# A change to a kernel

A Trainium2 kernel in raw Bass. Each change is traced through the code before it is run; then its result is given, and at the end why.

## The inputs

From the reference program:

~~~python
D_MODEL = 1024
BATCH = 1
SEQ = 256
DEPTH = 1
HEAD_DIM = 64
N_HEADS_FOX = 8
N_HEADS_MOBA = 8
FOX_WIDTH = N_HEADS_FOX * HEAD_DIM
MOBA_WIDTH = N_HEADS_MOBA * HEAD_DIM
MIX_WIDTH = FOX_WIDTH + MOBA_WIDTH
IN_WIDTH = 3 * FOX_WIDTH + 3 * MOBA_WIDTH + N_HEADS_FOX
Q_BLOCK = 128
MOBA_BLOCK = 256
MOBA_TOPK = 3
MOBA_Q_CHUNK = 64
NUM_BUCKETS = 32
MAX_DISTANCE = 128
N_EXPERTS = 32
TOP_K = 4
D_EXPERT = D_MODEL
SWIGLU_LIMIT = 7.0
SWIGLU_ALPHA = 1.702
EXPERT_ROW_BLOCK = 128
RMS_EPS = 1e-6
D_FF = 2816
F_GROUPS = 4
F_GROUP_CH = 128
F_WIDTH = F_GROUPS * F_GROUP_CH
DA_HEADS = 4
DA_HEAD_DIM = 64
DA_V_DIM = 2 * DA_HEAD_DIM
QK_WIDTH = DA_HEADS * 2 * DA_HEAD_DIM
V_WIDTH = DA_HEADS * DA_V_DIM
GATE_WIDTH = 2 * D_MODEL
IN_WIDTH_2 = F_WIDTH + 2 * QK_WIDTH + V_WIDTH + GATE_WIDTH
REL_BUCKETS = 32
REL_MAX_DIST = 128
NORM_EPS = 1e-6
SUBLN_EPS = 1e-5
_drawn_inputs = setup_inputs
def setup_inputs(seed=0):
    out = dict(first_inputs(seed))
    for name, value in second_inputs(seed + 1).items():
        if name != "x":
            out[name + "_2"] = value
    return out
def setup_inputs(seed=0):
    import zlib
    import numpy as np
    out = dict(_drawn_inputs(seed))
    spreads = {}
    factors = {'g_post_ffn': 3.39,
     'b_router': 2.841,
     'b_gate_up': 8.0,
     'b_down': 8.0,
     'ffn1_norm_2': 6.884,
     'mix_norm_2': 4.402,
     'lambda_q2_2': 37.52,
     'lambda_k2_2': 200.0,
     'subln_g_2': 179.325,
     'ffn2_norm_2': 29.562,
     'final_norm_2': 22.516,
     'rel_bias_2': 7.101,
     'lambda_k1_2': 4.118}
    for name, (base, spread) in spreads.items():
        noise = np.random.default_rng([zlib.crc32(name.encode()), seed]).standard_normal(out[name].shape)
        drawn = base * np.exp(spread * noise) if base else spread * noise
        out[name] = jnp.asarray(drawn.astype(out[name].dtype))
    for name, factor in factors.items():
        out[name] = (out[name] * factor).astype(out[name].dtype)
    return out
~~~

## The kernel

This version passes the check below. Parts that the changes do not touch are left out, as marked.

~~~python
import math
from contextlib import ExitStack
import concourse.bass as bass
import numpy as np
from concourse import mybir
F32 = mybir.dt.float32
F32R = mybir.dt.float32r
I32 = mybir.dt.int32
U32 = mybir.dt.uint32
ALU = mybir.AluOpType
ACT = mybir.ActivationFunctionType
AX = mybir.AxisListType.X
P = 128
T = 256
TT = T // P
D = 1024
KT = D // P
HALF = 512
DH = 64
NHEAD = 16
NE = 32
TOPK = 4
CH = 32
NCH = T // CH
INL = 3
QUARTERS = P // CH
QC = D // QUARTERS
# ... lines 28 to 33 left out
SLOTS = 4
SLAB = KT * D
# ... lines 36 to 47 left out
    for tt in range(TT):
# ... lines 49 to 61 left out
def two_blocks(nc, a, const1, const2, out):
    with ExitStack() as ctx:
        def sb(name, cols, parts=P, dt=F32):
            return ctx.enter_context(nc.sbuf_tensor(name, [parts, cols], dt))
# ... lines 66 to 70 left out
        def sem(name):
            if name not in sems:
                sems[name] = ctx.enter_context(nc.semaphore(name))
            return sems[name]
        PS = ctx.enter_context(nc.psum_tensor("PS", [P, 8, HALF], F32))
        ring = sb("ring", SLOTS * SLAB)
        ring_at = last_address(SLOTS * SLAB)
        X = sb("X", TT * D)[:, :].rearrange("p (t d) -> p t d", t=TT)
        XNf = sb("XN", TT * D)
        xn_at = last_address(TT * D)
        XN = XNf[:, :].rearrange("p (t d) -> p t d", t=TT)
        HTf = sb("HT", KT * T)
        ht_at = last_address(KT * T)
        HT = HTf[:, :].rearrange("p (k t) -> p k t", k=KT)
# ... lines 85 to 87 left out
        K1 = sb("ident", P)
        IOTA = sb("iota", P)
        ONES = sb("ones", P)
        VALS = sb("vals", 32 * 4)
        VC = sb("veccols", 104)
# ... lines 93 to 99 stand in the diff
            assert off + n <= ARENA_COLS
            v = arena[0:parts, off:off + n]
            if len(shape) == 2:
                v = v.rearrange("p (a b) -> p a b", a=shape[0])
            elif len(shape) == 3:
                v = v.rearrange("p (a b c) -> p a b c", a=shape[0], b=shape[1])
            return v
        ident = K1[:, :]
        ones = ONES[:, :]
        BIAS2 = area(0, 4, TT, T)
        GGF = area(2048, D)
        GGM = area(3072, D)
        SCORE_BANK = (0, 1, 5)
# ... lines 113 to 125 left out
        MR = [area(10240, D, parts=1), HTf[0:1, 0:D]]
        GB = HTf[:, D:D + 2 * QC].rearrange("p (a b) -> p a b", a=2)
        OH = area(4096, T, parts=NE)
        RB1 = area(4352, 8, parts=NE)
        VROWS = area(4480, P, parts=R_END)
        BK = area(12752, TT, T)
# ... lines 132 to 143 stand in the diff
        BKM = area(11776, TT * T)
        ESEL = [area(12288 + CH * j, CH) for j in range(2)]
        WR = area(5120, KT, NE)
        BRR = area(5376, NE, parts=1)
        BDN = area(4096, D, parts=NE)
        GTT = area(5440, T, parts=NE)
        LG = area(5696, TT, NE)
        MK = area(5760, TT, NE)
        RT = area(5824, TT, 64)
# ... lines 153 to 158 left out
        GS = area(4096, KT, T)
# ... lines 160 to 183 left out
        ADA, WIN, WOUT, MOE0 = [0, 1, 5, 6, 7, 8], [2, 3, 4], 9, 10
        FF1 = MOE0 + 3 * NE
# ... lines 186 to 188 left out
        slot_of, full_count, slab_before, uses, last_in = {}, {}, {}, [0] * SLOTS, [None] * SLOTS
# ... lines 190 to 203 left out
        def slab_view(g):
            s = slot_of[g]
            return ring[:, s * SLAB:(s + 1) * SLAB].rearrange("p (k n) -> p k n", k=KT)
# ... lines 207 to 238 left out
        def unit(kind, slab, n0, eng, op, dst, tt=0, gate_tile=None, gate=0, guard=0):
            made[eng] += 1
            u = dict(i=len(units), kind=kind, slab=slab, n0=n0, eng=eng, op=op, dst=dst, tt=tt, gate_tile=gate_tile,
                     gate=gate, guard=guard, ordinal=made[eng], pieces=[])
# ... lines 243 to 269 left out
        def ffn_units(base):
            used = [0] * KT
            for j in range(3):
                n = min(KT, FT - j * KT)
                gates = [unit("T", base + 2 * j, t * P, "A", "silu", GS[:, t, :], guard=used[t]) for t in range(n)]
# ... lines 275 to 297 left out
        release[WOUT] = (sem("wo_mm"), 1)
        for p, (slab, *_) in enumerate(pieces):
# ... lines 300 to 306 stand in the diff
        def before(e):
            return INL * e + 1
        def spare(e, c):
            return INL * (NE + 1) + 2 + (NCH - INL) * e + c - INL
        def spare_sel(e, c):
            return NE + 3 + (NCH - INL) * e + c - INL
        def to_spare(eng, counted):
            for s in counted:
                eng.wait_ge(sem(s), done(NE - 1))
                eng.sem_inc(sem(s), INL)
        def slab_wait(eng, g):
            eng.wait_ge(slot_full[slot_of[g]], full_count[g])
        def moe_slab_wait(eng, i, j):
            g = MOE0 + j
            eng.wait_ge(slot_full[g % SLOTS], i * 48 + full_count[g])
        def chunks(eng, count, e, body, counted):
            body(done(e, 0), 0)
            def level(c):
                if c == INL:
                    return
                with eng.If(count > CH * c):
                    body(done(e, c), c)
                    level(c + 1)
                with eng.Else():
                    for s in counted:
                        eng.wait_ge(s, done(e, c - 1))
# ... lines 333 to 342 stand in the diff
            return chunk.rearrange("p (i k) -> p k i", k=KT)
        def places(c):
            o = CH * (c % (GR // CH))
# ... lines 346 to 360 stand in the diff
            def expert_source(m, e):
# ... lines 362 to 368 stand in the diff
                    sp.wait_ge(sem("piece_mm"), PIECES0)
                elif g == WOUT2:
                    sp.wait_ge(sem("piece_mm"), down_done[0])
                elif prev is not None:
                    if MOE0 <= prev < FF1:
                        m = prev - MOE0
                        sp.wait_ge(expert_mm[m % 3], done(m // 3))
                    else:
# ... lines 377 to 383 stand in the diff
            with nc.allow_non_contiguous_dma(reason="a few small vectors"):
                small(VROWS[R_C:R_C + 8], a["c"].rearrange("o (k p) -> (o k) p", p=P), "vec_in")
                for r, n in ((R_GPM, "g_pre_mix"), (R_GPF, "g_pre_ffn"), (R_F1, "ffn1_norm_2"), (R_MN, "mix_norm_2"),
                             (R_F2, "ffn2_norm_2"), (R_ADA, "b_ada"), (R_SUB, "subln_g_2")):
                    v = a[n].rearrange("o (k p) -> (o k) p", p=P)
                    small(VROWS[r:r + v.shape[0]], v, "vec_in")
# ... lines 390 to 395 left out
                sp.wait_ge(*release[WOUT])
# ... lines 397 to 403 left out
            load(WOUT + SLOTS)
            with sp.Fori(0, NE // 4 - 1) as i:
                for j in range(12):
                    sp.wait_ge(expert_mm[j % 3], i * (4 * INL) + done(j // 3))
# ... lines 408 to 414 stand in the diff
                        for s in expert_mm:
                            sp.wait_ge(s, done(NE - 1))
# ... lines 417 to 423 stand in the diff
                    sp.dma_start(CS, const2[:, 0:4 * T].rearrange("p (t n) -> p t n", t=TT)).then_inc(sem("four_in"), 16)
                    sp.dma_start(CC, const2[:, 4 * T:5 * T].rearrange("p (a b) -> p a b", a=2)).then_inc(sem("four_in"), 16)
                    for j, n in enumerate(("lambda_q1_2", "lambda_k1_2", "lambda_q2_2", "lambda_k2_2")):
                        sp.dma_start(LAMR[:, j, :], a[n]).then_inc(sem("lam_in"), 16)
                load(g)
            for tt in range(TT):
                sp.wait_ge(sem("result_ready"), tt + 1)
                sp.dma_start(out[0, tt * P:(tt + 1) * P, :], XN[:, tt, :]).then_inc(sem("stored"), 16)
            sp.wait_ge(sem("stored"), 16 * TT)
        @block.gpsimd
        def _(pool):
            def load(dst, src, s):
                with nc.allow_non_contiguous_dma(reason="a few small vectors"):
                    pool.dma_start(dst, src).then_inc(sem(s), 16)
# ... lines 438 to 449 left out
            for n, (part, g) in enumerate(((2, "g_post_mix"), (5, "g_post_ffn"))):
# ... lines 451 to 455 left out
                for t in range(QUARTERS):
                    load(GB[CH * t:CH * t + 1, 0, :], a["b_ada"][:, part * D + t * QC:part * D + (t + 1) * QC], "gb_in")
                    load(GB[CH * t:CH * t + 1, 1, :], a[g][:, t * QC:(t + 1) * QC], "gb_in")
            pool.wait_ge(sem("wo_mm"), 1)
# ... lines 460 to 465 stand in the diff
                ins.then_inc(sem("pool_step"), 1)
# ... lines 467 to 486 left out
        def _(act):
            def load(dst, src, s):
                act.dma_start(dst, src).then_inc(sem(s), 16)
            load(IOTA[:, :], const1[:, C_IOTA:C_IOTA + P], "tri_in")
            load(TRI, const1[:, C_TRI:C_TRI + 2 * T].rearrange("p (t n) -> p t n", t=TT), "tri_in")
            def f(out_, in_, func=ACT.Copy, **kw):
                return nc.scalar.activation(out_, in_, func, **kw)
# ... lines 494 to 509 left out
            def copy_units(u0, u1):
                for u in units[u0:u1]:
# ... lines 512 to 514 left out
                        f(HH[:, u["dst"] % FT, :], u["gate_tile"]).then_inc(sem("hid_high"), 1)
                    if u["eng"] != "A":
                        continue
                    src = PS[:, u["i"] % 4, 0:(T if u["kind"] == "T" else HALF)]
# ... lines 519 to 526 left out
            def norm(k, scale, bias):
                for tt in range(TT):
# ... lines 529 to 532 left out
                    f(XN[:, tt, :], X[:, tt, :], ACT.Square, accum_out=ST[:, tt:tt + 1]).then_inc(sem("norm_ssq"), 1)
# ... lines 534 to 545 left out
                for n, kt in enumerate((2, 3, 6, 7)):
                    act.wait_ge(sem("norm_turned"), KT // 2 * k + kt // 2 + 1)
                    src = PS[:, kt // 2, (kt % 2) * T:(kt % 2 + 1) * T]
# ... lines 549 to 555 left out
                if k == 0:
                    for half in range(2):
                        act.wait_ge(sem("ht_A"), 2 * half + 2)
                        act.wait_ge(sem("ht_D"), 2 * half + 2)
                        ks = slice(half * KT // 2, (half + 1) * KT // 2)
                        f(HTH1[:, ks, :], HT[:, ks, :]).then_inc(sem("ht1_high"), 1)
            def post_norm(k):
# ... lines 563 to 569 stand in the diff
                    f(ST[:, 14 + tt:15 + tt], ST[:, 12 + tt:13 + tt], ACT.Sqrt).then_inc(sem("post_root"), 1)
# ... lines 571 to 578 left out
            for t in range(NHEAD + 2):
                if t < NHEAD:
# ... lines 581 to 585 left out
                    b, bank = t % 3, SCORE_BANK[t % 3]
# ... lines 587 to 600 left out
            for tt in range(TT):
                act.wait_ge(sem("router_max"), tt + 1)
                f(RT[:, tt, 16:20], RT[:, tt, 0:4], ACT.Exp, bias=RT[:, tt, 24:25],
                  accum_out=RT[:, tt, 25:26]).then_inc(sem("router_exp"), 1)
            for h in range(2):
                act.wait_ge(sem("htok_mm"), 3 + h)
                f(XN[:, 1, h * HALF:(h + 1) * HALF], PS[:, 2 + h, :]).then_inc(sem("htok_A"), 1)
            for s in ("sig", "sgt_sb", "y_A"):
                act.sem_inc(sem(s), 1)
            act.wait_ge(sem("routed"), 1)
            def gate(n, c):
# ... lines 612 to 640 stand in the diff
            split_until(down_done[0] + 2)
# ... lines 642 to 649 left out
            for t in range(8 + 2):
# ... lines 651 to 656 left out
                if t < 8:
# ... lines 658 to 664 left out
                    for c in range(2):
                        ins = f(PD[b][:, c, :], PS[:, b, c * T:(c + 1) * T], ACT.Exp,
                                bias=ST[:, 16 + 2 * b + c:17 + 2 * b + c],
# ... lines 668 to 684 left out
        def _(pe):
            mm = nc.tensor.matmul
# ... lines 687 to 804 left out
            for t in range(NHEAD + 3):
                if t < NHEAD:
# ... lines 807 to 812 left out
                    for qt in range(TT):
                        keys = P * (qt + 1)
                        bank = PS[:, b, P * qt:P * qt + keys]
# ... lines 816 to 864 left out
            mm(PS[0:1, 5, 2 * NE:3 * NE], ones[:, 0:1], MK[:, 1, :], start=False, stop=True).then_inc(sem("rank_mm"), 1)
            for tt in range(TT):
                ins = nc.tensor.transpose(PS[0:NE, 6, tt * P:(tt + 1) * P], GT[:, tt, 0:NE], ident)
            ins.then_inc(sem("gates_mm"), 1)
            pe.wait_ge(sem("gates_sb"), 1)
# ... lines 870 to 968 stand in the diff
                    for c in range(INL, NCH):
# ... lines 970 to 982 stand in the diff
                    for n, p in enumerate(slab_pieces):
# ... lines 984 to 1010 left out
            mm(PS[:, 7, 0:1], ones[0:1, :], ST[0:1, 79:80], start=True, stop=True).then_inc(sem("lam_mm"), 1)
            def scores(t, c):
                h, qt, bank = t // 2, t % 2, PS[:, t % 3, c * T:(c + 1) * T]
# ... lines 1014 to 1067 left out
        def _(dve):
# ... lines 1069 to 1074 left out
            def stt(out_, in0, scalar, in1, op0, op1):
                return v.scalar_tensor_tensor(out=out_, in0=in0, scalar=scalar, in1=in1, op0=op0, op1=op1)
# ... lines 1077 to 1089 left out
            def copy_units(u0, u1):
                waiting = None
                for u in units[u0:u1]:
# ... lines 1093 to 1108 left out
                    src = PS[:, u["i"] % 4, 0:(T if u["kind"] == "T" else HALF)]
                    dve.wait_ge(*u["ready"])
                    if u["op"] == "scale":
                        ins = v.tensor_scalar(u["dst"], src, DH ** -0.5, None, ALU.mult)
                    else:
                        ins = v.tensor_copy(u["dst"], src)
# ... lines 1115 to 1123 left out
            def norm(k, scale, bias, add=None):
                for tt in range(TT):
# ... lines 1126 to 1128 left out
                    v.tensor_scalar(XN[:, tt, :], X[:, tt, :], ST[:, 6 + tt:7 + tt], None, ALU.mult).then_inc(sem("xn"), 1)
# ... lines 1130 to 1143 left out
                for kt in (0, 1, 4, 5):
                    dve.wait_ge(sem("norm_turned"), KT // 2 * k + kt // 2 + 1)
                    src = PS[:, kt // 2, (kt % 2) * T:(kt % 2 + 1) * T]
# ... lines 1147 to 1151 left out
                if k == 0:
                    for half in range(2):
                        dve.wait_ge(sem("ht1_high"), half + 1)
                        ks = slice(half * KT // 2, (half + 1) * KT // 2)
                        v.tensor_tensor(HTL[:, ks, :], HT[:, ks, :], HTH1[:, ks, :], ALU.subtract).then_inc(sem("ht1_low"), 1)
# ... lines 1157 to 1169 stand in the diff
                def add(tt):
                    if tt == 0 and n is not None:
# ... lines 1172 to 1179 left out
            def ada_row(part, gb):
                dve.wait_ge(sem("ada_rows_mm"), part + 1)
                for t in range(QUARTERS):
                    r = MR[part > 1][:, t * QC:(t + 1) * QC]
                    src = PS[CH * t:CH * t + 1, 6, 0:QC]
# ... lines 1185 to 1192 left out
            def ada_cols(part):
                n = {0: 1, 1: 2, 3: 3, 4: 4}[part]
                dve.wait_ge(sem("ada_cols_mm"), n)
                bias = VC[:, R_ADA + 8 * part:R_ADA + 8 * part + 8]
                dst = AB[:, 8 * (n - 1):8 * n]
# ... lines 1198 to 1203 left out
            def gg_half(part, h):
                dve.wait_ge(sem("spread_mm"), 1 + h + (2 if part == 5 else 0))
                gg = GGM if part == 2 else GGF
# ... lines 1207 to 1232 left out
            for t in range(NHEAD + 3):
                if t < NHEAD:
                    b, bank = t % 3, SCORE_BANK[t % 3]
# ... lines 1236 to 1262 left out
            for tt in range(TT):
# ... lines 1264 to 1271 left out
                for k in range(TOPK):
# ... lines 1273 to 1276 left out
                    else:
                        link(stt(MK[:, tt, :], IOTA[:, 0:NE], ix, MK[:, tt, :], ALU.is_equal, ALU.add))
# ... lines 1279 to 1285 stand in the diff
                v.tensor_copy(XN[:, 0, h * HALF:(h + 1) * HALF], PS[:, h, :]).then_inc(sem("htok_D"), 1)
            dve.wait_ge(sem("rank_mm"), 1)
            rank = PS[:, 5, 0:2 * NE].rearrange("p (t e) -> p t e", t=TT)
            dve.wait_ge(sem("chosen"), 1)
            link(stt(POS[:, 0, :, 0:NE], rank, 999.0, MK, ALU.add, ALU.mult))
            link(v.tensor_scalar(POS[:, 0, :, 0:NE], POS[:, 0, :, 0:NE], -1000.0, None, ALU.add))
# ... lines 1292 to 1299 stand in the diff
            v.tensor_scalar(POS_HI, POS_RAW, 16, None, ALU.arith_shift_right)
# ... lines 1301 to 1307 stand in the diff
                for tt in range(TT):
                    ins = v.tensor_scalar(SEL[:, tt, :], IOTA[:, 0:CH * INL], POS[:, 0, tt, bass.ds(e, 1)], None, ALU.is_equal)
                ins.then_inc(sem("sel"), 1)
            def select_spare(e, c):
                o = CH * (c % INL)
                for tt in range(TT):
# ... lines 1314 to 1369 stand in the diff
                                    ALU.is_equal).then_inc(sem("bias2"), 1)
                    dve.wait_ge(sem("bias2"), e * 2 + 2)
                    for h in range(4):
                        acc = BIAS2[:, h, :, :].rearrange("p a b -> p (a b)")
# ... lines 1374 to 1380 stand in the diff
                        dve.wait_ge(sem("combined"), n - 1)
                        if c == INL:
# ... lines 1383 to 1392 stand in the diff
            copy_units(m1[0], m2[0])
# ... lines 1394 to 1411 left out
            for t in range(8 + 1):
# ... lines 1413 to 1418 left out
                if t >= 1:
# ... lines 1420 to 1424 left out
                    stt(pr[:, 0, :], pr[:, 0, :], r[:, 0:1], pr[:, 1, :], ALU.mult, ALU.add).then_inc(sem("diff_norm"), 1)
# ... lines 1426 to 1470 left out
~~~

## The check

Each version is built for the chip and then run in the instruction-level simulator with its race detector on. The run must end, and the outputs must be finite and agree with the reference within bounds. A version can fail by a data race, a semaphore race, a deadlock, NaN or inf, wrong values, a read of memory that it has not written, or a refusal by the build. The simulator fills memory that was never written with NaN and refuses most reads of bytes that still belong to an earlier tile. The race detector takes semaphore waits and drains, with what follows from them, as order. Queue order serves between TensorE's matmuls and transposes, except in the row-tile case below; on another engine it does not order a compute instruction's write after an earlier compute instruction's read, whatever the distance. It also counts as data races, when nothing orders them, two engines on one PSUM bank and 32-partition quadrant, reads included; two matmuls from different row tiles of one tiling mode into one bank and quadrant; and two Pool instructions in which different Q7 cores both read or both write the same 16 partitions, the cores being counted from each operand's start partition. A wait on an engine's compute instruction covers its earlier compute instructions. Most reads of SBUF or PSUM bytes last written under another tensor's name are refused, padding included.

## Change 1, to the kernel above

~~~diff
--- before.py
+++ after.py
@@ -93,7 +93,7 @@
         AB = sb("adacols", 32)
         ST = sb("stats", 96)
         COND = sb("cond", 8)
-        CNT = ctx.enter_context(nc.sbuf_tensor("counts", [1, NE + 2], I32))
+        CNT = ctx.enter_context(nc.sbuf_tensor("counts", [1, NE + 3], I32))
         toeplitz_dram = nc.dram_tensor("toeplitz_rows", (8, 384), F32, kind="Internal").ap()
         def area(off, *shape, parts=P):
             n = int(np.prod(shape))
@@ -132,12 +132,17 @@
         FEX = area(10240, 3, 16)
         MIXT = XNf[:, :].rearrange("p (k t) -> p k t", k=KT)
         GA = [area(3072 + QC * c, QC) for c in range(INL)]
-        HID = [area(5120 + QC * c, KT, CH) for c in range(INL)]
-        SG = [area(13272 + QC * c, TT, P) for c in range(INL)]
-        SGT = [area(13272 + QC * c, T) for c in range(INL)]
+        HID = [area(3840 + QC * c, KT, CH) for c in range(INL)]
+        SG = [[area(13272 + QC * (INL * b + c), TT, P) for c in range(INL)] for b in range(2)]
+        SGT = [[area(13272 + QC * (INL * b + c), T) for c in range(INL)] for b in range(2)]
+        YS = [area(14808 + HALF * c, HALF) for c in range(INL)]
         BGU = area(7168, 2 * D)
-        XTE = [HTf[:, QC * c:QC * (c + 1)].rearrange("p (k j) -> p k j", k=KT) for c in range(INL)]
+        BGU_UN = BGU.rearrange("p (u n) -> p u n", u=2)
+        XTE = [[HTf[:, QC * (INL * b + c):QC * (INL * b + c + 1)].rearrange("p (k j) -> p k j", k=KT)
+                for c in range(INL)] for b in range(2)]
         SEL = area(9216, TT, CH * INL)
+        ROW_BANK = (3, 0, 1)
+        DOWN_BANK = (2, 3, 2)
         GC, SIG, UC = (area(9728 + QC * j, QC) for j in range(3))
         POS = area(11520, NGR, TT, 33)
         GT = area(11652, TT, 33)
@@ -300,7 +305,7 @@
             release[slab] = (sem("split_low"), p + 1)
         release[WFA] = release[WFA + 1] = (sem("branches_mm"), KT)
         release[WOUT2] = (sem("wo_mm"), 2)
-        expert_mm = [sem("gate_mm"), sem("up_mm"), sem("expert_down_mm")]
+        expert_mm = [sem("first_half_mm"), sem("gate_up_mm"), sem("expert_down_mm")]
         slot_full = [sem(f"slot{s}_full") for s in range(SLOTS)]
         def done(e, c=INL - 1):
             return INL * e + c + 2
@@ -333,10 +338,10 @@
                         eng.sem_inc(s, INL - c)
             level(1)
         def load_count(eng, e):
-            return eng.value_load(CNT[0:1, bass.ds(e, 1)], min_val=0, max_val=T)
+            return eng.value_load(CNT[0:1, bass.ds(e + 1, 1)], min_val=0, max_val=T)
         def crowded(eng):
             eng.wait_ge(sem("routed"), 1)
-            return eng.If(eng.value_load(CNT[0:1, NE + 1:NE + 2], min_val=0, max_val=T) > CH * INL)
+            return eng.If(eng.value_load(CNT[0:1, NE + 2:NE + 3], min_val=0, max_val=T) > CH * INL)
         def last_piece(u):
             return next(n for n in (PIECES0, PIECES1, len(pieces)) if u["pieces"][-1] < n) - 1
         def turned(chunk):
@@ -346,15 +351,11 @@
             return IOTA[:, o:o + CH]
         def spot(c):
             return places(c).rearrange("p (o j) -> p o j", o=1).to_broadcast([P, QUARTERS, CH])
-        def total(tt, t):
-            return PS[:, 4 + t, QC * tt:QC * (tt + 1)]
-        def total_half(k, tt, h):
-            if k == 0:
-                return PS[:, 4 + 2 * tt + h, :]
-            return PS[:, 4 + 2 * h:6 + 2 * h, QC * tt:QC * (tt + 1)]
-        def half_row(k, row, h):
-            r = row[:, h * HALF:(h + 1) * HALF]
-            return r if k == 0 else r.rearrange("p (a b) -> p a b", a=2)
+        def total(tt, h):
+            return PS[:, 4 + 2 * tt + h, :]
+        def gate_up_view(g):
+            s = slot_of[g]
+            return ring[:, s * SLAB:(s + 1) * SLAB].rearrange("p (k u n) -> p k u n", k=KT // 2, u=2)
         block = ctx.enter_context(nc.Block())
         @block.sync
         def _(sp):
@@ -362,7 +363,11 @@
                 if m % 3 == 2:
                     return a["w_down"][0, bass.ds(e, 1)].rearrange("o (p k) n -> p (o k) n", p=P)
                 w = a["w_gate_up"][0, bass.ds(e, 1)].rearrange("o (p k) n -> p (o k) n", p=P)
-                return w[:, :, (m % 3) * D:(m % 3 + 1) * D]
+                return w[:, (m % 3) * KT // 2:(m % 3 + 1) * KT // 2, :]
+            def expert_slab(g):
+                if (g - MOE0) % 3 == 2:
+                    return slab_view(g)
+                return gate_up_view(g).rearrange("p k u n -> p k (u n)")
             def load(g):
                 prev = slab_before[g]
                 if g == MOE0 + 1:
@@ -377,7 +382,7 @@
                         sp.wait_ge(*release[prev])
                 m = g - MOE0
                 src = expert_source(m, m // 3) if MOE0 <= g < FF1 else sources[g]
-                dst = slab_view(g)[:, 0:src.shape[1], 0:src.shape[2]]
+                dst = expert_slab(g) if MOE0 <= g < FF1 else slab_view(g)[:, 0:src.shape[1], 0:src.shape[2]]
                 sp.dma_start(dst, src).then_inc(slot_full[slot_of[g]], 16)
             def small(dst, src, s):
                 sp.dma_start(dst, src).then_inc(sem(s), 16)
@@ -408,7 +413,7 @@
                     g = MOE0 + SLOTS + j
                     m = SLOTS + j
                     e = i * 4 + m // 3
-                    sp.dma_start(slab_view(g), expert_source(m, e)).then_inc(slot_full[g % SLOTS], 16)
+                    sp.dma_start(expert_slab(g), expert_source(m, e)).then_inc(slot_full[g % SLOTS], 16)
             for g in stream[stream.index(MOE0 + 3 * NE - 8):]:
                 if g == FF1:
                     with crowded(sp):
@@ -417,7 +422,7 @@
                         with sp.Fori(0, NE) as e:
                             sp.wait_ge(sem("combined"), spare(e, INL) - 1)
                             for j in range(3):
-                                sp.dma_start(slab_view(MOE0 + 2 + j), expert_source(j, e)).then_inc(sem("spare_in"), 16)
+                                sp.dma_start(expert_slab(MOE0 + 12 + j), expert_source(j, e)).then_inc(sem("spare_in"), 16)
                         sp.wait_ge(sem("combined"), spare(NE - 1, NCH - 1))
                 if g == WOUT2:
                     sp.wait_ge(sem("piece_mm"), down_done[0])
@@ -460,6 +465,10 @@
             for r in (NE, 2 * NE):
                 pool.memset(BGU[r:2 * r], 0.0).then_inc(sem("bgu_zero"), 1)
             pool.wait_ge(sem("bgu_zero"), 2)
+            pool.memset(SGT[1][0], 0.0).then_inc(sem("bgu_zero"), 1)
+            pool.wait_ge(sem("bgu_zero"), 3)
+            pool.memset(YS[0], 0.0).then_inc(sem("bgu_zero"), 1)
+            pool.wait_ge(sem("bgu_zero"), 4)
             step = [0]
             def link(ins):
                 step[0] += 1
@@ -563,7 +572,7 @@
                 for tt in range(TT):
                     for h in range(2):
                         b = 2 * tt + h
-                        f(half_row(k, XN[:, tt, :], h), total_half(k, tt, h), ACT.Square,
+                        f(XN[:, tt, h * HALF:(h + 1) * HALF], total(tt, h), ACT.Square,
                           accum_out=ST[:, 8 + b:9 + b]).then_inc(sem("post_ssq"), 1)
                 for tt in range(TT):
                     act.wait_ge(sem("post_ms"), TT * k + tt + 1)
@@ -612,29 +621,31 @@
                 act.wait_ge(sem("gate_min"), n)
                 act.wait_ge(sem("gated"), n - 1)
                 f(SIG, GC, ACT.Sigmoid, scale=1.702).then_inc(sem("sig"), 1)
-            def selections(n, c):
-                act.wait_ge(sem("sgt_mm"), n)
-                f(SGT[c % INL], PS[:, c % 2, 0:T]).then_inc(sem("sgt_sb"), 1)
+            def selections(b):
+                def body(n, c):
+                    act.wait_ge(sem("sgt_mm"), n)
+                    f(SGT[b][c % INL], PS[:, ROW_BANK[c % INL], 0:T]).then_inc(sem("sgt_sb"), 1)
+                return body
             def result(n, c):
                 act.wait_ge(sem("expert_down_mm"), n)
-                f(GA[c % INL], PS[:, 2 + c % 2, 0:QC]).then_inc(sem("y_A"), 1)
+                f(YS[c % INL], PS[:, DOWN_BANK[c % INL], :]).then_inc(sem("y_A"), 1)
             with act.Fori(0, NE // 4) as i:
                 for q in range(4):
                     e = i * 4 + q
                     n = load_count(act, e)
                     chunks(act, n, e, gate, [sem("sig")])
-                    chunks(act, n, e, selections, [sem("sgt_sb")])
+                    chunks(act, n, e, selections(q % 2), [sem("sgt_sb")])
                     chunks(act, n, e, result, [sem("y_A")])
             with crowded(act):
                 to_spare(act, ("sig", "sgt_sb", "y_A"))
                 with act.Fori(0, NE) as e:
                     for c in range(INL, NCH):
                         gate(spare(e, c), c)
-                        selections(spare(e, c), c)
+                        selections(0)(spare(e, c), c)
                         result(spare(e, c), c)
                 act.wait_ge(sem("combined"), spare(NE - 1, NCH - 1))
             load_root()
-            act.wait_ge(sem("combined"), done(NE - 1))
+            act.wait_ge(sem("combined"), done(NE))
             post_norm(1)
             norm(2, VC[:, R_F1:R_F1 + 8], None)
             copy_units(m1[0], m2[0])
@@ -870,99 +881,113 @@
             pe.wait_ge(sem("routed"), 1)
             pe.wait_ge(sem("bdn_in"), 16)
             for tt in range(TT):
-                for t in range(QUARTERS):
-                    ins = mm(total(tt, t), GTT[:, tt * P:(tt + 1) * P], BDN[:, t * QC:(t + 1) * QC],
-                             start=tt == 0, stop=False, skip_group_check=True)
+                for h in range(2):
+                    ins = mm(total(tt, h), GTT[:, tt * P:(tt + 1) * P], BDN[:, h * HALF:(h + 1) * HALF],
+                             start=True, stop=False, skip_group_check=True)
             ins.then_inc(sem("bias_out_mm"), 1)
-            for s in ("xt_mm", "gate_mm", "up_mm", "sgt_mm", "expert_down_mm", "combined"):
+            for s in ("xt_mm", "first_half_mm", "gate_up_mm", "sgt_mm", "expert_down_mm", "combined"):
                 pe.sem_inc(sem(s), 1)
             pe.wait_ge(sem("htok_A"), 2)
             pe.wait_ge(sem("htok_D"), 2)
             def gather(n, c):
-                if c >= 2:
-                    pe.wait_ge(sem("xt_sb"), n - 2)
                 o = CH * (c % INL)
                 for tt in range(TT):
                     for t in range(QUARTERS):
-                        ins = mm(PS[CH * t:CH * (t + 1), c % 2, 0:QC], SEL[:, tt, o:o + CH],
+                        ins = mm(PS[CH * t:CH * (t + 1), ROW_BANK[c % INL], 0:QC], SEL[:, tt, o:o + CH],
                                  XN[:, tt, t * QC:(t + 1) * QC], start=tt == 0, stop=tt == 1)
                 ins.then_inc(sem("xt_mm"), 1)
-            def quarters(bank, lhs, w, bias=None):
-                if bias is not None:
-                    col0, selector = bias
+            def half_products(slab, half, b, c, esel):
+                w = gate_up_view(slab)
+                for k in range(-1 if half == 0 else 0, KT // 2):
                     for t in range(QUARTERS):
-                        mm(PS[CH * t:CH * (t + 1), bank, 0:QC], selector, BGU[:, col0 + t * QC:col0 + (t + 1) * QC],
-                           start=True, stop=False)
-                for k in range(KT):
-                    for t in range(QUARTERS):
-                        ins = mm(PS[CH * t:CH * (t + 1), bank, 0:QC], lhs(k), w[:, k, t * QC:(t + 1) * QC],
-                                 start=bias is None and k == 0, stop=k == KT - 1)
+                        q = slice(t * QC, (t + 1) * QC)
+                        lhs, rhs = (esel, BGU_UN[:, :, q]) if k < 0 else (XTE[b][c % INL][:, KT // 2 * half + k, :], w[:, k, :, q])
+                        ins = mm(PS[CH * t:CH * (t + 1), c % INL, :].rearrange("p (u n) -> p u n", u=2), lhs, rhs,
+                                 start=k < 0, stop=half == 1 and k == KT // 2 - 1)
                 return ins
-            def gate(slab, esel):
+            def first_half(slab, b, esel):
                 def body(n, c):
                     pe.wait_ge(sem("xt_sb"), n)
                     if c >= 2:
-                        pe.wait_ge(sem("gate_min"), n - 2)
-                    quarters(c % 2, lambda k: XTE[c % INL][:, k, :], slab_view(slab), (0, esel)).then_inc(sem("gate_mm"), 1)
+                        pe.wait_ge(sem("y_A"), n - 1 - c)
+                    half_products(slab, 0, b, c, esel).then_inc(sem("first_half_mm"), 1)
                 return body
-            def up(slab, esel):
+            def second_half(slab, b):
                 def body(n, c):
-                    if c >= 2:
-                        pe.wait_ge(sem("up_clip"), n - 2)
-                    quarters(2 + c % 2, lambda k: XTE[c % INL][:, k, :], slab_view(slab), (D, esel)).then_inc(sem("up_mm"), 1)
+                    half_products(slab, 1, b, c, None).then_inc(sem("gate_up_mm"), 1)
                 return body
-            def selections(n, c):
-                pe.wait_ge(sem("sel_gates"), n)
-                if c >= 2:
-                    pe.wait_ge(sem("sgt_sb"), n - 2)
-                for tt in range(TT):
-                    ins = nc.tensor.transpose(PS[:, c % 2, tt * P:(tt + 1) * P], SG[c % INL][:, tt, :], ident)
-                ins.then_inc(sem("sgt_mm"), 1)
+            def selections(b):
+                def body(n, c):
+                    pe.wait_ge(sem("sel_gates"), n)
+                    if c:
+                        pe.wait_ge(sem("up_clip"), n - 1)
+                    for tt in range(TT):
+                        ins = nc.tensor.transpose(PS[:, ROW_BANK[c % INL], tt * P:(tt + 1) * P], SG[b][c % INL][:, tt, :], ident)
+                    ins.then_inc(sem("sgt_mm"), 1)
+                return body
+            def gather_next(n, c):
+                pe.wait_ge(sem("sgt_sb"), n - INL)
+                if c:
+                    pe.wait_ge(sem("up_clip"), n - INL - 1)
+                gather(n, c)
             def down(slab):
                 def body(n, c):
                     pe.wait_ge(sem("hid"), n)
-                    if c >= 2:
+                    if c == 1:
+                        pe.wait_ge(sem("xt_sb"), n + INL - 1)
+                    elif c >= 2:
                         pe.wait_ge(sem("y_A"), n - 2)
-                    quarters(2 + c % 2, lambda k: HID[c % INL][:, k, :], slab_view(slab)).then_inc(sem("expert_down_mm"), 1)
+                    for k in range(0, KT, 2):
+                        for h in range(2):
+                            for j in range(2):
+                                g = 2 * h + j
+                                ins = mm(PS[CH * g:CH * (g + 1), DOWN_BANK[c % INL], :], HID[c % INL][:, k + j, :],
+                                         slab_view(slab)[:, k + j, h * HALF:(h + 1) * HALF], start=k == 0, stop=k == KT - 2)
+                    ins.then_inc(sem("expert_down_mm"), 1)
                 return body
-            def combine(n, c):
-                pe.wait_ge(sem("sgt_sb"), n)
-                pe.wait_ge(sem("y_A"), n)
-                for tt in range(TT):
-                    for t in range(QUARTERS):
-                        ins = mm(total(tt, t), SGT[c % INL][CH * t:CH * (t + 1), tt * P:(tt + 1) * P],
-                                 GA[c % INL][CH * t:CH * (t + 1), :], start=False, stop=False, skip_group_check=True)
-                ins.then_inc(sem("combined"), 1)
+            def combine(b):
+                def body(n, c):
+                    for tt in range(TT):
+                        for h in range(2):
+                            r = slice(2 * CH * h, 2 * CH * (h + 1))
+                            ins = mm(total(tt, h), SGT[b][c % INL][r, tt * P:(tt + 1) * P], YS[c % INL][r, :],
+                                     start=False, stop=False, skip_group_check=True)
+                    ins.then_inc(sem("combined"), 1)
+                return body
             pe.wait_ge(sem("bgu_in"), 16)
-            pe.wait_ge(sem("bgu_zero"), 2)
-            n0 = pe.value_load(CNT[0:1, 0:1], min_val=0, max_val=T)
+            pe.wait_ge(sem("bgu_zero"), 4)
+            n = load_count(pe, 0)
             pe.wait_ge(sem("sel"), 2)
-            chunks(pe, n0, 0, gather, [sem("xt_mm")])
+            chunks(pe, n, 0, gather, [sem("xt_mm")])
             with pe.Fori(0, NE // 4) as i:
                 for q in range(4):
                     e = i * 4 + q
-                    slab = MOE0 + 3 * q
-                    n, nn = (load_count(pe, e), load_count(pe, e + 1)) if q == 0 else (nn, n_after)
+                    slab, b = MOE0 + 3 * q, q % 2
+                    if q == 0:
+                        n_before, n, n_next = load_count(pe, e - 1), load_count(pe, e), load_count(pe, e + 1)
+                    else:
+                        n_before, n, n_next = n, n_next, n_after
                     moe_slab_wait(pe, i, 3 * q)
                     pe.wait_ge(sem("esel"), e + 1)
                     pe.wait_ge(sem("xt_sb"), done(e))
-                    chunks(pe, n, e, gate(slab, ESEL[q % 2]), [sem("gate_mm")])
+                    pe.wait_ge(sem("sgt_sb"), before(e))
+                    chunks(pe, n, e, first_half(slab, b, ESEL[b]), [sem("first_half_mm")])
                     moe_slab_wait(pe, i, 3 * q + 1)
+                    chunks(pe, n, e, second_half(slab + 1, b), [sem("gate_up_mm")])
+                    if q < 3:
+                        n_after = load_count(pe, e + 2)
                     pe.wait_ge(sem("y_A"), before(e))
-                    chunks(pe, n, e, up(slab + 1, ESEL[q % 2]), [sem("up_mm")])
-                    pe.wait_ge(sem("gate_min"), done(e))
-                    chunks(pe, n, e, selections, [sem("sgt_mm")])
-                    pe.wait_ge(sem("sgt_sb"), done(e))
+                    chunks(pe, n, e, selections(b), [sem("sgt_mm")])
                     pe.wait_ge(sem("sel"), e + 3)
-                    chunks(pe, nn, e + 1, gather, [sem("xt_mm")])
+                    chunks(pe, n_next, e + 1, gather_next, [sem("xt_mm")])
+                    chunks(pe, n_before, e, combine(1 - b), [sem("combined")])
                     moe_slab_wait(pe, i, 3 * q + 2)
                     pe.wait_ge(sem("up_clip"), done(e))
                     chunks(pe, n, e, down(slab + 2), [sem("expert_down_mm")])
-                    if q < 3:
-                        n_after = load_count(pe, e + 2)
-                    chunks(pe, n, e, combine, [sem("combined")])
+            pe.wait_ge(sem("y_A"), before(NE))
+            chunks(pe, load_count(pe, NE - 1), NE, combine(1), [sem("combined")])
             with crowded(pe):
-                to_spare(pe, ("gate_mm", "up_mm", "sgt_mm", "expert_down_mm", "combined"))
+                to_spare(pe, ("first_half_mm", "gate_up_mm", "sgt_mm", "expert_down_mm"))
                 with pe.Fori(0, NE) as e:
                     pe.wait_ge(sem("spare_in"), e * 48 + 48)
                     pe.wait_ge(sem("esel"), e + NE + 2)
@@ -970,13 +995,13 @@
                         n = spare(e, c)
                         pe.wait_ge(sem("sel"), spare_sel(e, c))
                         gather(n, c)
-                        gate(MOE0 + 2, ESEL[0])(n, c)
-                        up(MOE0 + 3, ESEL[0])(n, c)
-                        pe.wait_ge(sem("gate_min"), n)
-                        selections(n, c)
-                        pe.wait_ge(sem("up_clip"), n)
-                        down(MOE0 + 4)(n, c)
-                        combine(n, c)
+                        first_half(MOE0 + 12, 0, ESEL[0])(n, c)
+                        second_half(MOE0 + 13, 0)(n, c)
+                        selections(0)(n, c)
+                        down(MOE0 + 14)(n, c)
+                        pe.wait_ge(sem("sgt_sb"), n)
+                        pe.wait_ge(sem("y_A"), n)
+                        combine(0)(n, c)
             def down_products(b):
                 for j, slab_pieces in enumerate(down_pieces[b]):
                     pe.wait_ge(sem("hid_low"), FT * b + min(FT, KT * (j + 1)))
@@ -1157,13 +1182,13 @@
             def post_norm(k, gg):
                 for tt in range(TT):
                     m, r = ST[:, 12 + tt:13 + tt], ST[:, 88 + tt:89 + tt]
-                    dve.wait_ge(sem("post_ssq"), 8 if k else 2 * tt + 2)
+                    dve.wait_ge(sem("post_ssq"), 4 * k + 2 * tt + 2)
                     link(v.tensor_tensor(m, ST[:, 8 + 2 * tt:9 + 2 * tt], ST[:, 9 + 2 * tt:10 + 2 * tt], ALU.add))
                     v.tensor_scalar(m, m, 1.0 / D, 1e-6, ALU.mult, ALU.add).then_inc(sem("post_ms"), 1)
                     dve.wait_ge(sem("post_root"), TT * k + tt + 1)
                     link(v.reciprocal(r, ST[:, 14 + tt:15 + tt]))
                     for h in range(2):
-                        ins = stt(half_row(k, XN[:, tt, :], h), total_half(k, tt, h), r, half_row(k, gg, h), ALU.mult, ALU.mult)
+                        ins = stt(XN[:, tt, h * HALF:(h + 1) * HALF], total(tt, h), r, gg[:, h * HALF:(h + 1) * HALF], ALU.mult, ALU.mult)
                     link(ins)
                     v.tensor_tensor(X[:, tt, :], X[:, tt, :], XN[:, tt, :], ALU.add).then_inc(sem("x_ver"), 1)
             def add_result(weight, n, whole, count):
@@ -1279,7 +1304,8 @@
                         link(v.tensor_scalar(r[:, 32:64], IOTA[:, 0:NE], ix, g, ALU.is_equal, ALU.mult))
                         link(v.tensor_tensor(GT[:, tt, 0:NE], GT[:, tt, 0:NE], r[:, 32:64], ALU.add))
             v.memset(GT[:, :, NE:NE + 1], 0.0)
-            v.memset(CNT[0:1, NE:NE + 2], 0)
+            v.memset(CNT[0:1, 0:1], 0)
+            v.memset(CNT[0:1, NE + 1:NE + 3], 0)
             v.memset(POS, -1000.0).then_inc(sem("chosen"), 1)
             for h in range(2):
                 dve.wait_ge(sem("htok_mm"), 1 + h)
@@ -1292,8 +1318,8 @@
             for g in range(1, NGR):
                 v.tensor_scalar(POS[:, g, :, 0:NE], POS[:, 0, :, 0:NE], -float(GR * g), None, ALU.add)
             link(v.tensor_reduce(RT[0:1, 0, 32:33], PS[0:1, 5, 2 * NE:3 * NE], AX, ALU.max))
-            v.tensor_copy(CNT[0:1, NE + 1:NE + 2], RT[0:1, 0, 32:33])
-            v.tensor_copy(CNT[0:1, 0:NE], PS[0:1, 5, 2 * NE:3 * NE]).then_inc(sem("routed"), 1)
+            v.tensor_copy(CNT[0:1, NE + 2:NE + 3], RT[0:1, 0, 32:33])
+            v.tensor_copy(CNT[0:1, 1:NE + 1], PS[0:1, 5, 2 * NE:3 * NE]).then_inc(sem("routed"), 1)
             dve.wait_ge(sem("gates_mm"), 1)
             v.tensor_copy(GTT, PS[0:NE, 6, 0:T]).then_inc(sem("gates_sb"), 1)
             dve.wait_ge(sem("pos_in"), 32)
@@ -1301,7 +1327,7 @@
             link(v.tensor_scalar(POS_LO, POS_RAW, 65535, None, ALU.bitwise_and))
             v.tensor_copy(POS_HF, POS_HI)
             v.tensor_copy(POS_LF, POS_LO).then_inc(sem("pos_parts"), 1)
-            for s in ("sel", "gate_min", "gated", "up_clip", "product", "hid", "sel_gates", "xt_sb", "bias2"):
+            for s in ("sel", "gate_min", "up_clip", "gated", "product", "hid", "sel_gates", "xt_sb", "bias2"):
                 dve.sem_inc(sem(s), 1)
             dve.wait_ge(sem("routed"), 1)
             def select(e):
@@ -1314,56 +1340,54 @@
                     ins = v.tensor_scalar(SEL[:, tt, o:o + CH], places(c), POS[:, c // (GR // CH), tt, bass.ds(e, 1)], None,
                                           ALU.is_equal)
                 ins.then_inc(sem("sel"), 1)
-            def spread(n, c):
-                dve.wait_ge(sem("xt_mm"), n)
-                v.transpose(XTE[c % INL], turned(PS[:, c % 2, 0:QC])).then_inc(sem("xt_sb"), 1)
-            def gates(e):
+            def spread(b):
+                def body(n, c):
+                    dve.wait_ge(sem("xt_mm"), n)
+                    v.transpose(XTE[b][c % INL], turned(PS[:, ROW_BANK[c % INL], 0:QC])).then_inc(sem("xt_sb"), 1)
+                return body
+            def gates(e, b):
                 def body(n, c):
                     for tt in range(TT):
-                        ins = v.tensor_scalar(SG[c % INL][:, tt, :].rearrange("p (o j) -> p o j", o=QUARTERS), spot(c),
+                        ins = v.tensor_scalar(SG[b][c % INL][:, tt, :].rearrange("p (o j) -> p o j", o=QUARTERS), spot(c),
                                               POS[:, c // (GR // CH), tt, bass.ds(e, 1)], GT[:, tt, bass.ds(e, 1)],
                                               ALU.is_equal, ALU.mult)
                     ins.then_inc(sem("sel_gates"), 1)
                 return body
-            def gate(n, c):
-                dve.wait_ge(sem("gate_mm"), n)
+            def products(n, c):
+                ga = GA[c % INL]
+                dve.wait_ge(sem("gate_up_mm"), n)
                 dve.wait_ge(sem("sig"), n - 1)
                 dve.wait_ge(sem("gated"), n - 1)
-                v.tensor_scalar(GC, PS[:, c % 2, 0:QC], 7.0, None, ALU.min).then_inc(sem("gate_min"), 1)
+                v.tensor_scalar(GC, PS[:, c % INL, 0:QC], 7.0, None, ALU.min).then_inc(sem("gate_min"), 1)
+                dve.wait_ge(sem("hid"), n - 1)
+                v.tensor_scalar(UC, PS[:, c % INL, QC:2 * QC], 7.0, -7.0, ALU.min, ALU.max).then_inc(sem("up_clip"), 1)
                 dve.wait_ge(sem("sig"), n)
                 dve.wait_ge(sem("gate_min"), n)
-                v.tensor_tensor(GA[c % INL], GC, SIG, ALU.mult).then_inc(sem("gated"), 1)
-            def up(n, c):
-                ga = GA[c % INL]
-                dve.wait_ge(sem("up_mm"), n)
-                dve.wait_ge(sem("hid"), n - 1)
-                v.tensor_scalar(UC, PS[:, 2 + c % 2, 0:QC], 7.0, -7.0, ALU.min, ALU.max).then_inc(sem("up_clip"), 1)
+                v.tensor_tensor(ga, GC, SIG, ALU.mult).then_inc(sem("gated"), 1)
                 dve.wait_ge(sem("up_clip"), n)
                 dve.wait_ge(sem("gated"), n)
                 stt(ga, UC, 1.0, ga, ALU.add, ALU.mult).then_inc(sem("product"), 1)
                 dve.wait_ge(sem("product"), n)
                 v.transpose(HID[c % INL], turned(ga)).then_inc(sem("hid"), 1)
-            n0 = dve.value_load(CNT[0:1, 0:1], min_val=0, max_val=T)
+            n = load_count(dve, 0)
             select(0)
             v.tensor_scalar(ESEL[0], ones[:, 0:CH], ident[:, 0:1], None, ALU.mult).then_inc(sem("esel"), 1)
             dve.wait_ge(sem("bias_out_mm"), 1)
-            chunks(dve, n0, 0, spread, [sem("xt_sb")])
+            chunks(dve, n, 0, spread(0), [sem("xt_sb")])
             with dve.Fori(0, NE // 4) as i:
                 for q in range(4):
                     e = i * 4 + q
-                    n = load_count(dve, e) if q == 0 else nn
+                    n = load_count(dve, e) if q == 0 else n_next
                     dve.wait_ge(sem("combined"), before(e))
-                    chunks(dve, n, e, gates(e), [sem("sel_gates")])
-                    dve.wait_ge(sem("up_mm"), before(e))
+                    chunks(dve, n, e, gates(e, q % 2), [sem("sel_gates")])
+                    dve.wait_ge(sem("first_half_mm"), before(e))
                     v.tensor_scalar(ESEL[(q + 1) % 2], ones[:, 0:CH], ident[:, bass.ds(e + 1, 1)], None,
                                     ALU.mult).then_inc(sem("esel"), 1)
                     dve.wait_ge(sem("xt_mm"), done(e))
-                    nn = load_count(dve, e + 1)
+                    n_next = load_count(dve, e + 1)
                     select(e + 1)
-                    chunks(dve, n, e, gate, [sem("gate_min"), sem("gated")])
-                    chunks(dve, n, e, up, [sem("up_clip"), sem("product"), sem("hid")])
-                    dve.wait_ge(sem("up_mm"), done(e))
-                    chunks(dve, nn, e + 1, spread, [sem("xt_sb")])
+                    chunks(dve, n, e, products, [sem("gate_min"), sem("up_clip"), sem("gated"), sem("product"), sem("hid")])
+                    chunks(dve, n_next, e + 1, spread((q + 1) % 2), [sem("xt_sb")])
                     dve.wait_ge(sem("buckets_ready"), 1)
                     dve.wait_ge(sem("bias2"), e * 2 + 1)
                     v.tensor_scalar(BKM, BK.rearrange("p a b -> p (a b)"), IOTA[:, bass.ds(e, 1)], None,
@@ -1374,7 +1398,7 @@
                         ins = stt(acc, BKM, VALS[:, bass.ds(e * 4 + h, 1)], acc, ALU.mult, ALU.add)
                     ins.then_inc(sem("bias2"), 1)
             with crowded(dve):
-                to_spare(dve, ("gate_min", "gated", "up_clip", "product", "hid", "sel_gates"))
+                to_spare(dve, ("gate_min", "up_clip", "gated", "product", "hid", "sel_gates"))
                 with dve.Fori(0, NE) as e:
                     for c in range(INL, NCH):
                         n = spare(e, c)
@@ -1383,10 +1407,9 @@
                             v.tensor_scalar(ESEL[0], ones[:, 0:CH], ident[:, bass.ds(e, 1)], None,
                                             ALU.mult).then_inc(sem("esel"), 1)
                         select_spare(e, c)
-                        gates(e)(n, c)
-                        spread(n, c)
-                        gate(n, c)
-                        up(n, c)
+                        gates(e, 0)(n, c)
+                        spread(0)(n, c)
+                        products(n, c)
                 dve.wait_ge(sem("combined"), spare(NE - 1, NCH - 1))
             post_norm(1, GGF)
             norm(2, VC[:, R_F1:R_F1 + 8], None)
~~~

### Trace

1. Hunks in order.
 - CNT grows to 35 columns and its indices shift by one.
 - HID moves to arena 3840..4608. SG/SGT become double, 13272..14808. YS is new at 14808..16344. XTE doubles to HTf 0..1536. ROW_BANK is (3,0,1) and DOWN_BANK is (2,3,2).
 - `expert_mm` is renamed; `load_count` and `crowded` are re-indexed; `total` is re-cut to bank 4+2tt+h; `gate_up_view` is new.
 - The sync queue loads w_gate_up by k halves, and the spare slabs become MOE0+12+j.
 - Pool adds memsets of SGT[1][0] and YS[0].
 - ACT: `post_norm` views, `selections(b)`, `result` into YS, final wait `done(NE)`.
 - PE: fused gate/up in banks 0..2, new down layout, combine delayed by one expert.
 - DVE: post_ssq counts, CNT writes, `products`, double buffers.

2. Counts. CNT[0]=0, CNT[1..32] hold the counts, CNT[33]=0, CNT[34] the maximum. `load_count(e-1)` at e=0 reads column 0; `load_count(e+2)` at e=30 reads column 33; `load_count(pe, NE-1)` reads column 32. The memsets cover 0 and 33..34 and the copies cover 1..32 and 34, all before or at `routed`. Every read column is written. The PE rotation `n_before, n, n_next = n, n_next, n_after` gives e-1, e, e+1 at q=1..3.

3. Slabs. `(m % 3) * KT // 2` gives k rows 0:4 and 4:8, each 2048 columns: 4·2048 = 8192 = SLAB. `w[:, k, :, q]` is [128,2,256], which is 512 moving columns. It pairs with XTE index `KT // 2 * half + k`. Gate is u=0 and up is u=1 in both w and `BGU_UN`, matching the columns DVE reads (0:QC and QC:2*QC). Spare indices 12, 13, 14 give residues 0, 1, 2, so `expert_slab` picks the right view, and PE uses the same three. The wait for all `expert_mm` at `done(NE-1)` precedes the overwrite.

4. Accumulation flags. Chunk c opens each quadrant with `start=k < 0`, on the bias product, and closes at half 1, k=3. Does anything clear bits in banks 0..2 between the halves? PE issues only first_half and second_half there, chunk c in bank c, one quadrant per t. The Trainium skill's PSUM page limits a first_mm clear to the bank and quadrants written, so the sums survive.

5. Banks before first_half. Bank 0 last held gather c=1 and bank 1 gather c=2; `xt_sb >= done(e)` covers both reads, and `sgt_sb >= before(e)` covers the earlier transposes. Bank 2 held down c=0 and c=2 of e-1: for c=2, n-1-c = 3e+4-3 = 3e+1 = done(e-1) on y_A. At e=0 this is 1, met by the initial increment. The first gather uses banks 3, 0, 1 after `htok_A` 2 and `htok_D` 2, whose copies read banks 0..3. Three different banks need no xt_sb wait among themselves.

6. Banks for selections and gather_next. Selection c=0 writes bank 3, last held by down c=1 of e-1 (y_A before(e)=3e+1) and gather c=0 (xt_sb). c=1 writes bank 0 after `up_clip >= n-1`, i.e. products c=0; c=2 likewise for bank 1. gather_next c waits sgt_sb at n-3 = done(e,c), and up_clip at n-4 = done(e,c-1) for c above 0. If expert e skipped a chunk, the Else arm raises the counts after the previous chunk's count was met, so a real chunk is never overtaken.

7. Banks for down. c=0 uses bank 2 after `up_clip >= done(e)`, so products c=2 has read it. c=1 uses bank 3: n+2 = 3e+5 = done(e+1,0) on xt_sb, exactly the spread of gather_next c=0. c=2 uses bank 2 after y_A done(e,0). No ACT read of one of these banks meets a DVE read of the same bank, since PE writes between them behind both.

8. Down and combine values. Quadrant 2h+j holds parity j of column half h; `start=k == 0` opens each quadrant once. Combine contracts rows 64h..64h+63, summing both parities and selecting tokens through SGT, which `spot` repeats over four quadrants. Do two row tiles meet in one bank? h=0 writes banks 4 and 6, h=1 writes 5 and 7, always from its own row tile. The K=32 bias products come earlier and are separated by `bias_out_mm`, through DVE's spread and PE's xt_sb wait.

9. The first combine, e=0, uses n_before=0. Chunk 0 still runs with SGT[1][0] and YS[0]; both memsets are full 128-row regions and PE waits bgu_zero 4. It adds zero. combined goes 1 to 2, and the Else adds 2, giving 4 = done(0). Expert 31 is combined after the loop: y_A >= before(NE)=97 = done(31). Chunks 1 and 2 of SGT[1] have no direct sgt_sb wait here. ACT issues selections before results and a wait covers earlier ACT instructions, even through the Else chain. The end value is 100 = done(NE), which ACT awaits.

10. Reuse of double buffers. gates(e) writes SG[b] after combined >= 3e+1, which is iteration e-1's combine of expert e-2, the last reader of SGT[b]. YS[c] is rewritten after expert_down_mm, which PE issues behind combine(e-1). spread(e+1) overwrites XTE of e-1 after DVE awaited gate_up_mm of e. HID is rewritten after gate_up_mm of e, behind down(e-1). ESEL uses first_half_mm before(e), and only half 0 reads it.

11. Deadlock question. PE's selections need sel_gates(e) and up_clip; DVE's gates(e) need combine of iteration e-1, already queued before down(e-1). products need only gate_up_mm and ACT's sig. ACT's selections follow all its gates, and PE's gather_next then needs sgt_sb, which selections supply. DVE's spread(e+1) comes after products and needs gather_next; down c=1 needs that spread. The circle never closes.

12. Crowded path. Counts of the raised semaphores reach 97+3=100; combined, xt_mm and xt_sb already reach 100 from index 32. spare(0,3) = 101. Each spare chunk ends in sgt_sb and y_A waits before combine, and DVE waits combined n-1, so chunks are serial. c=5 shares bank 2 between gate_up and down, and the hid wait orders that.

13. post_norm(1). ACT squares banks 4, 5, 6, 7 in order. DVE at tt=0 waits 4+2 = 6, so banks 4 and 5 are finished while ACT reads 6 and 7. At tt=1 it waits 8.

14. Arena overlaps. HID[1..2] lies on BDN (4096..5120), read by the bias products; DVE waits bias_out_mm first. HID[0] lies on GGM's tail, read earlier by DVE in post_norm(0), whose stt is linked. XTE[1][1..2] lies on GB's columns; GB's consumers and any other users of 14040..16344, with ARENA_COLS, are in omitted lines. Pool's new memsets stand after `wo_mm` 1 in the queue.

15. Weighing. No printed line yields a fault. The riskiest new access is down c=1 into bank 3 just after the next expert's gather, closed by `pe.wait_ge(sem("xt_sb"), n + INL - 1)`. The residue of doubt is any unseen arena tenants. The forecast is a pass.

Verdict before the run: it passes the check (chance of passing: 80 in 100).

### Result

The version passed the check. It also gave the right result on a Trainium2 chip.

## Why change 1 passed

A near version failed with a data race:

~~~text
PsumBankConflict: PSUM bank conflict (core 0): PE WRITE(PS) and the earlier DVE READ(PS) both use PSUM bank 0, partitions 0-31, and nothing orders them: the earlier instruction is DVE instruction #290 and engine PE is only synchronized with DVE instructions through #289.
Prior Instruction I-9535 : DVE StreamTranspose wait:S[xt_mm]>=3 out=[dt.float32@HT_set+256:[[2048, 128], [1, 256]]] in=[dt.float32@PS_set:[[4096, 128], [1, 8], [8, 32]]]  update:S[xt_sb]++1
[cut]
~~~

From that version to this one:

~~~diff
--- before.py
+++ after.py
@@ -970,4 +970,6 @@
                     moe_slab_wait(pe, i, 3 * q)
                     pe.wait_ge(sem("esel"), e + 1)
+                    pe.wait_ge(sem("xt_sb"), done(e))
+                    pe.wait_ge(sem("sgt_sb"), before(e))
                     chunks(pe, n, e, first_half(slab, b, ESEL[b]), [sem("first_half_mm")])
                     moe_slab_wait(pe, i, 3 * q + 1)
~~~

The easiest place to break was the start of `first_half`. Chunk c writes bank `c % INL`, while the gather of chunk c sits in `ROW_BANK = (3, 0, 1)`. Chunk 0's first matmul therefore overwrites bank 0, which the spread of chunk 1 reads. The body's own `pe.wait_ge(sem("xt_sb"), n)` covers only spread 0 at that point, since n is `done(e, 0)`.

The near version lacks two waits, and its message fits that. The earlier read waits `xt_mm>=3`, which is `done(0, 1)`, and writes HT+256, which is `XTE[0][1]`. PE was synchronized only through #289, likely spread 0. The PE write is likely expert 0's chunk 0 bias product.

`pe.wait_ge(sem("xt_sb"), done(e))` makes all three spreads finish first. The earlier kernel had that same line ahead of its gate products. The neighbouring `pe.wait_ge(sem("sgt_sb"), before(e))` covers ACT's reads of the last expert's transposes. `gather_next` waits only for the chunks it runs, so a next expert with fewer chunks could leave a read uncovered, as with one chunk after two (after three, the `y_A` wait of down chunk 2 covers them); without that wait alone: not run.

The deciding rule is that two engines on one bank and quadrant need an order. It comes from the check and the message, and the Trainium skill's PSUM page agrees.

The trace in hindsight. The forecast was right. Step 5 decided it: "`xt_sb >= done(e)` covers both reads" names the very banks and wait that the near version lacked. Step 15 ranked another access, down chunk 1 into bank 3, as riskiest; its wait, 3e+5, is recounted correctly.

Step 11 is false in "products need only gate_up_mm and ACT's sig": the body also waits on DVE's own gated, hid, gate_min, up_clip and product. No cycle follows.

Step 14 left any other arena tenants of 14040..16344, GB's consumers and ARENA_COLS to omitted lines; the pass settles these for the simulated run.

To carry over. When a change shifts which PSUM bank each chunk's stages use, check for every first write which other chunk's data that bank last held, and that the wait counts that chunk's reader rather than the writer's own chunk.
